# A change to a kernel

A Trainium2 kernel in Tile. Each change is traced through the code before it is run; then its result is given, and at the end why.

## The inputs

From the reference program:

~~~python
D_MODEL = 2048
BATCH = 1
SEQ = 256
DEPTH = 1
DEC_BATCH = 1
DEC_SEQ = 64
PAST_LEN = 256
CHUNK = 64
D_POOL = D_MODEL // 2
POOL_WINDOWS = (2, 4, 8, 16)
N_POOL_GROUPS = len(POOL_WINDOWS)
POOL_GC = D_POOL // N_POOL_GROUPS
POOL_HIST = max(POOL_WINDOWS) - 1
HEAD_DIM = 64
N_HEADS = (D_MODEL - D_POOL) // HEAD_DIM
N_KV_HEADS = 4
GROUP = N_HEADS // N_KV_HEADS
WINDOW = 128
WIN_CHUNKS = WINDOW // CHUNK
D_Q = N_HEADS * HEAD_DIM
D_KV = N_KV_HEADS * HEAD_DIM
D_IN = D_POOL + D_Q + 2 * D_KV
D_FF = ((8 * D_MODEL + 3 * 256 - 1) // (3 * 256)) * 256
EPS = 1e-6
NEG = -1e30
kernel_name = "hymba_pool_swa_sink_stream_step"
_drawn_inputs = setup_inputs
def setup_inputs(seed: int = 0) -> dict:
    key = jax.random.key(seed)
    ks = jax.random.split(key, 20)
    n = jax.random.normal
    f32 = jnp.float32
    def gain(k):
        return 1.0 + 0.02 * n(k, (DEPTH, D_MODEL), f32)
    return {
        "x_prompt": n(ks[0], (BATCH, SEQ, D_MODEL), f32),
        "x_sample": n(ks[1], (DEC_BATCH, DEC_SEQ, D_MODEL), f32),
        "cache_k": n(ks[2], (DEPTH, DEC_BATCH, WINDOW, N_KV_HEADS, HEAD_DIM), f32),
        "cache_v": n(ks[3], (DEPTH, DEC_BATCH, WINDOW, N_KV_HEADS, HEAD_DIM), f32),
        "state_pool": n(ks[4], (DEPTH, DEC_BATCH, POOL_HIST, D_POOL), f32),
        "g_mix_pre": gain(ks[5]),
        "w_in": n(ks[6], (DEPTH, D_MODEL, D_IN), f32) * D_MODEL ** -0.5,
        "pool_w": n(ks[7], (DEPTH, N_POOL_GROUPS, POOL_GC, POOL_GC), f32) * POOL_GC ** -0.5,
        "pool_scale": 1.0 + 0.02 * n(ks[8], (DEPTH, D_POOL), f32),
        "attn_sinks": 0.5 * n(ks[9], (DEPTH, N_HEADS), f32),
        "w_out": n(ks[10], (DEPTH, D_MODEL, D_MODEL), f32) * D_MODEL ** -0.5,
        "g_mix_post": gain(ks[11]),
        "g_ffn_pre": gain(ks[12]),
        "w_gate": n(ks[13], (DEPTH, D_MODEL, D_FF), f32) * D_MODEL ** -0.5,
        "w_up": n(ks[14], (DEPTH, D_MODEL, D_FF), f32) * D_MODEL ** -0.5,
        "w_down": n(ks[15], (DEPTH, D_FF, D_MODEL), f32) * D_FF ** -0.5,
        "g_ffn_post": gain(ks[16]),
    }
def setup_inputs(seed=0):
    import zlib
    import numpy as np
    out = dict(_drawn_inputs(seed))
    spreads = {}
    factors = {'g_mix_pre': 2.74,
     'pool_scale': 3.675,
     'attn_sinks': 64.0,
     'g_mix_post': 3.53,
     'g_ffn_pre': 3.482,
     'g_ffn_post': 18.075}
    for name, (base, spread) in spreads.items():
        noise = np.random.default_rng([zlib.crc32(name.encode()), seed]).standard_normal(out[name].shape)
        drawn = base * np.exp(spread * noise) if base else spread * noise
        out[name] = __import__('jax').numpy.asarray(drawn.astype(out[name].dtype))
    for name, factor in factors.items():
        out[name] = (out[name] * factor).astype(out[name].dtype)
    return out
~~~

## The kernel

This version passes the check below.

~~~python
import itertools
from contextlib import ExitStack
import numpy as np
import concourse.bass as bass
import concourse.tile as tile
from concourse import mybir
from concourse.masks import make_identity
from concourse._compat import with_exitstack
F32 = mybir.dt.float32
F32R = mybir.dt.float32r
AF = mybir.ActivationFunctionType
ALU = mybir.AluOpType
AX = mybir.AxisListType
TAIL = ((0, 1, "v"), (1, 2, "g"), (3, 1, "g"), (4, 2, "p"), (6, 2, "p"), (8, 2, "v"), (10, 1, "p"), (11, 1, "p"), (12, 2, "g"), (14, 2, "v"))
LNEXP = "natural_log_exp_and_others"
P = 128
D = 2048
KT = D // P
NPR = 256
NSA = 64
T = NPR + NSA
CH = 64
HIST = 15
UW = HIST + NPR + HIST + NSA
USA = HIST + NPR + HIST
FF = 5632
NFF = FF // P
NH = NFF // 2
EPS = 1e-6
AHEAD = 2
LEAD = 2
WINS = (2, 4, 8, 16)
C_PRE, C_POST, C_FPRE, C_FPOST, C_PSC, C_SINK, C_CNT = 0, 16, 32, 48, 64, 72, 80
NPAR = C_CNT + 64
@with_exitstack
def trunk_kernel(ctx, tc, xT, wkv, wi, wo, wgu, wg, wu, wd, pw, par, ckT, cv, spT, yT, okT, ovT, ocv, ou):
    nc = tc.nc
    top = ctx.enter_context(tc.tile_pool(name="top", bufs=1))
    wp = ctx.enter_context(tc.tile_pool(name="wp", bufs=3))
    big = ctx.enter_context(tc.tile_pool(name="big", bufs=1))
    ps = ctx.enter_context(tc.tile_pool(name="ps", bufs=4, space=bass.MemoryType.PSUM))
    tmp = ctx.enter_context(tc.tile_pool(name="tmp", bufs=2))
    def bank(tag, name):
        return ps.tile([P, 512], F32, tag=tag, name=name)
    def split(raw, n, name, eng):
        hi = wp.tile([P, 1024], F32R, tag="whi", name=f"hi_{name}")
        (eng.copy if eng is nc.scalar else eng.tensor_copy)(hi[:, :n], raw[:, :n])
        lo = wp.tile([P, 1024], F32R, tag="wlo", name=f"lo_{name}")
        nc.vector.tensor_tensor(lo[:, :n], raw[:, :n], hi.bitcast(F32)[:, :n], op=ALU.subtract)
        return hi, lo
    raws, turn = [(wp, "wraw", 3)], itertools.count()
    def chunk(src, kc, name, eng=nc.scalar):
        w = src.shape[2]
        n = kc * w
        pool, tag, bufs = raws[next(turn) % len(raws)]
        raw = pool.tile([P, 1024], F32, tag=tag, name=f"raw_{name}", bufs=bufs)
        nc.sync.dma_start(raw[:, :n].rearrange("p (k w) -> p k w", k=kc), src)
        hi, lo = split(raw, n, name, eng)
        return (hi[:, :n].rearrange("p (k w) -> p k w", k=kc),
                lo[:, :n].rearrange("p (k w) -> p k w", k=kc))
    def mm3(out, wh, wl, xh, xl, start, stop):
        nc.tensor.matmul(out, wh, xh, start=start, stop=False)
        nc.tensor.matmul(out, wh, xl, start=False, stop=False)
        nc.tensor.matmul(out, wl, xh, start=False, stop=stop)
    nc.scalar.preload_act_table_set(LNEXP)
    pr = top.tile([P, NPAR], F32, name="pr")
    nc.scalar.dma_start(pr, par)
    ident = top.tile([P, P], F32, name="ident")
    make_identity(nc, ident)
    ones = top.tile([P, P], F32, name="ones")
    nc.vector.memset(ones, 1.0)
    eps = top.tile([P, 1], F32, name="eps")
    nc.vector.memset(eps, EPS)
    def keep_warm(n, name):
        w = bank("a", f"warm_{name}")
        for _ in range(n):
            nc.tensor.matmul(w[:, :P], ones, ones, start=True, stop=True)
    def col(base, i):
        return pr[:, base + i : base + i + 1]
    def rstd(parts, name):
        ss = bank("a", f"ss_{name}")
        for i, q in enumerate(parts):
            nc.tensor.matmul(ss[:, :T], ones, q, start=(i == 0), stop=(i == len(parts) - 1))
        ln = tmp320(f"ln_{name}", "sq")
        nc.scalar.activation(ln, ss[:, :T], AF.Ln, bias=eps, scale=1.0 / D)
        v = tmp320(f"v_{name}")
        nc.vector.tensor_scalar(v, ss[:, :T], 1.0 / D, EPS, op0=ALU.mult, op1=ALU.add)
        y0 = ln
        nc.scalar.activation(y0, ln, AF.Exp, scale=-0.5)
        nc.vector.scalar_tensor_tensor(v, v, -0.5, y0, op0=ALU.mult, op1=ALU.mult)
        nc.vector.tensor_tensor(v, v, y0, op=ALU.mult)
        r = top.tile([P, T], F32, name=f"r_{name}", tag="r")
        nc.vector.scalar_tensor_tensor(r, v, 1.5, y0, op0=ALU.add, op1=ALU.mult)
        return r
    def scaled_split(hi, lo, src, g):
        nc.scalar.activation(hi, src, AF.Copy, scale=g)
        nc.vector.scalar_tensor_tensor(lo, src, g, hi.bitcast(F32), op0=ALU.mult, op1=ALU.subtract)
    def tmp320(name, tag="ev", bufs=3):
        return tmp.tile([P, T], F32, tag=tag, name=name, bufs=bufs)
    x = big.tile([P, KT, T], F32, tag="C", name="x")
    h1 = [big.tile([P, 2, 4, T], F32R, tag=f"A{i}", name=f"h1_{i}") for i in range(4)]
    def h1s(k):
        return h1[k // 4][:, 0, k % 4, :], h1[k // 4][:, 1, k % 4, :]
    keep_warm(9, "0")
    kv = [bank("g", f"kv_{m}") for m in range(4)]
    for k0, n in ((0, 1), (1, 1)) + tuple((k, 2) for k in range(2, KT, 2)):
        nc.sync.dma_start(x[:, k0 : k0 + n, :], xT[:, k0 : k0 + n, :])
        for k in range(k0, k0 + n):
            nc.scalar.activation(h1s(k)[0], x[:, k, :], AF.Copy, scale=col(C_PRE, k))
        wh, wl = chunk(wkv[:, k0 : k0 + n, :], n, f"kv{k0}", eng=nc.vector if k0 == 0 else nc.scalar)
        for k in range(k0, k0 + n):
            hh, hl = h1s(k)
            nc.vector.scalar_tensor_tensor(hl, x[:, k, :], col(C_PRE, k), hh.bitcast(F32),
                                           op0=ALU.mult, op1=ALU.subtract)
            for i, (ws, xs) in enumerate(((wh, hh), (wh, hl), (wl, hh))):
                for m in range(4):
                    nc.tensor.matmul(kv[m][:, :T], ws[:, k - k0, m * P : (m + 1) * P], xs,
                                     start=k == 0 and i == 0, stop=k == KT - 1 and i == 2)
    acc = top.tile([P, T], F32, name="acc0", tag="acc")
    for k in range(KT):
        if k == 0:
            nc.gpsimd.tensor_tensor(acc, x[:, 0, :], x[:, 0, :], op=ALU.mult)
        else:
            sq = tmp320(f"sqx{k}", "sq")
            nc.gpsimd.tensor_tensor(sq, x[:, k, :], x[:, k, :], op=ALU.mult)
            nc.gpsimd.tensor_tensor(acc, acc, sq, op=ALU.add)
    actx = ExitStack()
    at = actx.enter_context(tc.tile_pool(name="at", bufs=1))
    def gemm(specs, xs, evac, tag="g", kt=KT, ck=8, between=(), accs=None, first=True, last=True):
        accs = accs or [bank(tag[i % len(tag)], f"acc_{s[1]}") for i, s in enumerate(specs)]
        for c0 in range(0, kt, ck):
            n = min(ck, kt - c0)
            parts = [chunk(src(c0, n), n, f"{nm}_{c0}") for src, nm in specs]
            for step in between[c0 // ck : c0 // ck + 1]:
                for fn in step:
                    fn()
            for i, (wh, wl) in enumerate(parts):
                for k in range(n):
                    xh, xl = xs(c0 + k)
                    mm3(accs[i][:, :T], wh[:, k, :], wl[:, k, :], xh, xl,
                        first and c0 + k == 0, last and c0 + k == kt - 1)
        for i in range(len(specs)):
            evac(i, accs[i])
    q = big.tile([P, 2, 5, 8, CH], F32R, tag="C", name="q")
    def win(m):
        return lambda c, n: wi[m, :, c : c + n, :]
    def q_evac(i):
        def evac(_, acc):
            z = tmp320(f"z_{i}")
            nc.vector.tensor_tensor(z, acc[:, :T], r0, op=ALU.mult)
            zc = z.rearrange("p (c n) -> p c n", n=CH)
            nc.scalar.copy(q[:, 0, :, i, :], zc)
            nc.vector.tensor_tensor(q[:, 1, :, i, :], zc, q.bitcast(F32)[:, 0, :, i, :], op=ALU.subtract)
        return evac
    def q_tile(i, tag="g", between=()):
        gemm([(win(i), f"q{i}")], h1s, q_evac(i), tag=tag, between=between)
    first_q = {}
    def q_first(i):
        gemm([(win(i), f"q{i}")], h1s, lambda _, acc: first_q.update({i: acc}), tag="a")
    q_first(0)
    r0 = rstd([acc], "0")
    q_first(1)
    kT = at.tile([P, 2, 2, 512], F32R, name="kT")
    kraw = at.tile([P, 2, P], F32, name="kraw", tag="win", bufs=2)
    nc.sync.dma_start(kraw, ckT)
    cvr = at.tile([P, 2, 2, CH], F32, name="cvr", tag="win", bufs=2)
    nc.sync.dma_start(cvr, cv)
    nc.vector.memset(kT.bitcast(F32)[:, :, :, 448:512], 0.0)
    nc.scalar.copy(kT[:, 0, :, 320:448], kraw)
    nc.vector.tensor_tensor(kT[:, 1, :, 320:448], kraw, kT.bitcast(F32)[:, 0, :, 320:448], op=ALU.subtract)
    nc.scalar.dma_start(okT[:, :, 128:192], kraw[:, :, 64:128])
    nc.scalar.dma_start(ocv, cvr[:, 1])
    nsink = at.tile([P, 8], F32, name="nsink")
    nc.vector.tensor_scalar(nsink, pr[:, C_SINK : C_SINK + 8], -1.0, None, op0=ALU.mult)
    kvf = at.tile([P, 4, T], F32, name="kvf", tag="dd")
    kf, vf = kvf[:, 0:2, :], kvf[:, 2:4, :]
    for a in range(2):
        nc.vector.tensor_tensor(kf[:, a, :], kv[a][:, :T], r0, op=ALU.mult)
        nc.scalar.copy(kT[:, 0, a, :T], kf[:, a, :])
        nc.vector.tensor_tensor(kT[:, 1, a, :T], kf[:, a, :], kT.bitcast(F32)[:, 0, a, :T], op=ALU.subtract)
    for a in range(2):
        nc.vector.tensor_tensor(vf[:, a, :], kv[2 + a][:, :T], r0, op=ALU.mult)
    nc.scalar.dma_start(okT[:, :, 0:128], kf[:, :, 128:256])
    nc.scalar.dma_start(okT[:, :, 192:256], kf[:, :, 256:320])
    nc.scalar.dma_start(ovT, vf[:, :, 128:320])
    halves = (slice(0, CH), slice(CH, P))
    vb = big.tile([P, 7, 2, 2, P], F32R, tag="X", name="vb")
    for e in range(2):
        nc.gpsimd.memset(vb.bitcast(F32)[halves[e], :, :, :, halves[1 - e]], 0.0)
        for c in range(2):
            nc.scalar.copy(vb[halves[e], 5 + c, 0, :, halves[e]], cvr[halves[e], c])
            nc.vector.tensor_tensor(vb[halves[e], 5 + c, 1, :, halves[e]], cvr[halves[e], c],
                                    vb.bitcast(F32)[halves[e], 5 + c, 0, :, halves[e]], op=ALU.subtract)
    flat = kvf.rearrange("p m t -> p (m t)")
    for w in range(-1, 5):
        n = P if w < 4 else CH
        vt = bank("a", f"vt_{w}")
        for a in range(2):
            t0 = (2 + a) * T + CH * w
            nc.tensor.transpose(vt[:n, a * P : (a + 1) * P], flat[:, t0 : t0 + n], ident)
        vv = vt[:, : 2 * P].rearrange("p (a f) -> p a f", a=2)
        for e in range(2):
            if 0 <= w + e <= 4:
                src = vv[halves[e], :, halves[e]]
                nc.scalar.copy(vb[halves[e], w + e, 0, :, halves[e]], src)
                nc.vector.tensor_tensor(vb[halves[e], w + e, 1, :, halves[e]], src,
                                        vb.bitcast(F32)[halves[e], w + e, 0, :, halves[e]], op=ALU.subtract)
    for i in range(2):
        q_evac(i)(0, first_q[i])
    u = {}
    def u_group(g):
        ug = at.tile([P, 2, UW], F32, tag="u", name=f"u_{g}", bufs=2)
        u[g] = ug
        nc.gpsimd.memset(ug[:, :, 0:HIST], 0.0)
        nc.sync.dma_start(ug[:, :, HIST + NPR : USA], spT[:, 2 * g : 2 * g + 2, :])
    def u_tile(i, between=()):
        ug = u[i // 2][:, i % 2, :]
        def evac(_, acc):
            nc.vector.tensor_tensor(ug[:, HIST : HIST + NPR], acc[:, :NPR], r0[:, :NPR], op=ALU.mult)
            nc.vector.tensor_tensor(ug[:, USA:UW], acc[:, NPR:T], r0[:, NPR:T], op=ALU.mult)
        gemm([(win(8 + i), f"u{i}")], h1s, evac, between=between)
    M = [big.tile([P, 2, 4, T], F32R, tag=f"B{i}", name=f"M_{i}") for i in range(4)]
    chunks = (
        (0, 0, 0, (0,)),
        (64, 0, 0, (0, 1)),
        (128, 0, 0, (0, 1, 2)),
        (192, 0, 64, (1, 2, 3)),
        (256, 256, 0, (4, 5, 6)),
    )
    def attend_s(c, a):
        q0, w0, v0, blocks = chunks[c]
        nb = len(blocks)
        vs = slice(v0, v0 + CH * nb)
        nm = f"{c}_{a}"
        S = []
        for e in range(2):
            s = bank("a", f"S_{nm}_{e}")
            S.append(s.rearrange("p (j n) -> p j n", j=2))
            rows = slice(64 * e, 64 * e + 64)
            for j in range(2):
                i0 = 4 * a + 2 * j
                lh, ll = (q[rows, hl, c, i0 : i0 + 2, :].rearrange("p i n -> p (i n)") for hl in range(2))
                kh, kl = (kT[rows, hl, a, w0 : w0 + 256] for hl in range(2))
                o = s[:, 256 * j : 256 * j + 256]
                nc.tensor.matmul(o, lh, kh, start=True, stop=False)
                nc.tensor.matmul(o, lh, kl, start=False, stop=False)
                nc.tensor.matmul(o, ll, kh, start=False, stop=True)
        st = at.tile([P, 5, 4], F32, tag="st", name=f"st_{nm}", bufs=2)
        mx, ng, den, sk = st[:, 0], st[:, 1], st[:, 2], st[:, 3]
        ns = nsink[:, 4 * a : 4 * a + 4]
        pt = at.tile([P, 2, 3, 2, CH], F32, tag="P", name=f"P_{nm}", bufs=2)
        for e in range(2):
            nc.vector.reduce_max(mx[:, 2 * e : 2 * e + 2], S[e][:, :, vs], axis=AX.X)
        nc.vector.scalar_tensor_tensor(ng, mx, -0.125, ns, op0=ALU.mult, op1=ALU.min)
        nc.vector.tensor_tensor(sk, ng, ns, op=ALU.subtract)
        for e in range(2):
            for j in range(2):
                g = 2 * e + j
                nc.scalar.activation(pt[:, j, :nb, e, :], S[e][:, j, vs].rearrange("p (n k) -> p n k", k=CH),
                                     AF.Exp, bias=ng[:, g : g + 1], scale=0.125, accum_out=den[:, g : g + 1])
        nc.scalar.activation(sk, sk, AF.Exp)
        nc.vector.tensor_tensor(den, den, sk, op=ALU.add)
        nc.vector.reciprocal(den, den)
        for e in range(2):
            for j in range(2):
                g = 2 * e + j
                nc.vector.tensor_scalar(pt[:, j, :nb, e, :], pt[:, j, :nb, e, :], den[:, g : g + 1], None,
                                        op0=ALU.mult)
        return pt
    def attend_t(c, a, pt):
        nb = len(chunks[c][3])
        tp = at.tile([P, 2, 3, 256], F32R, tag="PT", name=f"PT_{c}_{a}")
        flat_p = pt.rearrange("p j n e k -> p j n (e k)")
        for b0 in range(0, nb, 2):
            m = min(2, nb - b0)
            tb = bank("a", f"T_{c}_{a}_{b0}")
            for b in range(m):
                for j in range(2):
                    o = 256 * b + P * j
                    nc.tensor.transpose(tb[:, o : o + P], flat_p[:, j, b0 + b, :], ident)
            src = tb[:, : 256 * m].rearrange("p (b n) -> p b n", b=m)
            nc.scalar.copy(tp[:, 0, b0 : b0 + m, :], src)
            nc.vector.tensor_tensor(tp[:, 1, b0 : b0 + m, :], src, tp.bitcast(F32)[:, 0, b0 : b0 + m, :],
                                    op=ALU.subtract)
        return tp
    def attend_o(c, a, tp):
        q0, _, _, blocks = chunks[c]
        O = bank("a", f"O_{c}_{a}")
        for b, t in enumerate(blocks):
            vh, vl = (vb[:, t, hl, a, :] for hl in range(2))
            nc.tensor.matmul(O[:, :256], vh, tp[:, 0, b, :], start=(b == 0), stop=False)
            nc.tensor.matmul(O[:, :256], vh, tp[:, 1, b, :], start=False, stop=False)
            nc.tensor.matmul(O[:, :256], vl, tp[:, 0, b, :], start=False, stop=(b == len(blocks) - 1))
        mh, ml = (M[2 + a][:, hl, :, q0 : q0 + CH] for hl in range(2))
        ov = O[:, :256].rearrange("p (i n) -> p i n", i=4)
        nc.scalar.copy(mh, ov)
        nc.vector.tensor_tensor(ml, ov, mh.bitcast(F32), op=ALU.subtract)
    sums = {}
    def pool_win(i):
        g = i // 2
        w = WINS[g]
        s, lo = u[g][:, i % 2, :], 0
        for step in (1, 2, 4, 8):
            if step >= w:
                break
            last = 2 * step == w
            s2 = at.tile([P, UW], F32, tag="sum" if last else "win", name=f"win_{i}_{step}", bufs=2)
            lo += step
            nc.gpsimd.tensor_tensor(s2[:, lo:], s[:, lo:], s[:, lo - step : UW - step], op=ALU.add)
            s = s2
        sums[i] = s
    def pool_prep(g):
        ug = u[g]
        gs = slice(2 * g, 2 * g + 2)
        nc.scalar.dma_start(ou[:, gs, 0:HIST], ug[:, :, NPR : NPR + HIST])
        nc.scalar.dma_start(ou[:, gs, HIST:], ug[:, :, UW - HIST : UW])
        wh, wl = chunk(pw[g], 2, f"pw{g}")
        cnt = pr[:, C_CNT + 16 * g : C_CNT + 16 * g + 16]
        dd = at.tile([P, 2, 2, T], F32R, tag="dd", name=f"dd_{g}")
        for k in range(2):
            s, uk = sums[2 * g + k], ug[:, k, :]
            a, b = HIST + 16, HIST + NPR
            nc.vector.tensor_tensor(s[:, HIST:a], s[:, HIST:a], cnt, op=ALU.mult)
            nc.vector.tensor_tensor(s[:, HIST:a], s[:, HIST:a], uk[:, HIST:a], op=ALU.subtract)
            for r in (slice(a, b), slice(USA, UW)):
                nc.vector.scalar_tensor_tensor(s[:, r], s[:, r], 1.0 / WINS[g], uk[:, r],
                                               op0=ALU.mult, op1=ALU.subtract)
            for r, o in ((slice(HIST, b), slice(0, NPR)), (slice(USA, UW), slice(NPR, T))):
                nc.scalar.copy(dd[:, 0, k, o], s[:, r])
                nc.vector.tensor_tensor(dd[:, 1, k, o], s[:, r], dd.bitcast(F32)[:, 0, k, o], op=ALU.subtract)
        return g, wh, wl, dd
    def pool_mm(g, wh, wl, dd):
        for o in range(2):
            acc = bank("a", f"po_{g}_{o}")
            for k in range(2):
                sl = slice(o * P, o * P + P)
                mm3(acc[:, :T], wh[:, k, sl], wl[:, k, sl], dd[:, 0, k, :], dd[:, 1, k, :], k == 0, k == 1)
            i = 2 * g + o
            mh, ml = M[i // 4][:, 0, i % 4, :], M[i // 4][:, 1, i % 4, :]
            nc.scalar.activation(mh, acc[:, :T], AF.Copy, scale=col(C_PSC, i))
            nc.vector.scalar_tensor_tensor(ml, acc[:, :T], col(C_PSC, i), mh.bitcast(F32),
                                           op0=ALU.mult, op1=ALU.subtract)
    state = {}
    def st_s(c, a):
        return lambda: state.update({(c, a): attend_s(c, a)})
    def st_t(c, a):
        return lambda: state.update({(c, a): attend_t(c, a, state[c, a])})
    def st_o(c, a):
        return lambda: attend_o(c, a, state[c, a])
    def st_prep(g):
        return lambda: state.update({g: pool_prep(g)})
    def st_mm(g):
        return lambda: pool_mm(*state[g])
    def unit(n):
        cur = [(c, a) for a in range(2) for c in range(5)]
        first = [st_t(*cur[n - 1])] if 0 < n <= len(cur) else []
        first += [st_s(*cur[n])] if n < len(cur) else []
        return [first, [st_o(*cur[n - 1])] if 0 < n <= len(cur) else []]
    for i in range(2, 5):
        q_tile(i)
    for i in range(3):
        q_tile(5 + i, between=unit(i))
    n = 3
    for g in (3, 2, 1, 0):
        u_group(g)
        for i in (2 * g + 1, 2 * g):
            steps = unit(n)
            if i % 2 == 0 and g < 3:
                steps[0] = steps[0] + [st_prep(g + 1)]
            elif g < 2:
                steps[0] = [st_mm(g + 2)] + steps[0]
            u_tile(i, between=steps)
            pool_win(i)
            n += 1
    st_prep(0)()
    def Ms(k):
        m = M[(2, 1, 3, 0)[k // 4]]
        return m[:, 0, k % 4, :], m[:, 1, k % 4, :]
    x2 = big.tile([P, KT, T], F32, tag="X", name="x2")
    for c in range(4):
        nc.sync.dma_start(x2[:, 4 * c : 4 * c + 4, :], xT[:, 4 * c : 4 * c + 4, :])
    mix = big.tile([P, KT, T], F32, tag="C", name="mix")
    acc1 = top.tile([P, T], F32, name="acc1", tag="acc")
    last_sq = []
    def wout(m):
        return lambda c, n: wo[m, :, c : c + n, :]
    def sq_acc(m, src, acc, nm):
        if m == 0:
            nc.scalar.activation(acc, src, AF.Square)
        else:
            s = tmp320(f"sq_{nm}_{m}", "sq")
            nc.scalar.activation(s, src, AF.Square)
            if m == KT - 1:
                last_sq.append(s)
            else:
                nc.gpsimd.tensor_tensor(acc, acc, s, op=ALU.add)
    for m0 in range(0, KT, 2):
        between = ([st_mm(1)], [st_mm(0)]) if m0 == 0 else ()
        def evac(i, a, m0=m0):
            m = m0 + i
            sq_acc(m, a[:, :T], acc1, "mix")
            nc.scalar.activation(mix[:, m, :], a[:, :T], AF.Copy, scale=col(C_POST, m))
        gemm([(wout(m), f"o{m}") for m in (m0, m0 + 1)], Ms, evac, between=between)
        if m0 == 0:
            actx.close()
            fctx = ctx.enter_context(tc.tile_pool(name="ff", bufs=1))
            raws += [(fctx, "wraw2", 3)]
        if m0 == 2:
            pf = fctx.tile([P, 2, 2, AHEAD, T], F32R, tag="A4", name="pf")
            for i, src in enumerate((x2, mix)):
                for k in range(AHEAD):
                    scaled_split(pf[:, i, 0, k, :], pf[:, i, 1, k, :], src[:, k, :], col(C_FPRE, k))
    ahead = chunk(wgu[:, 0:AHEAD, :], AHEAD, "gu0")
    r1 = rstd([acc1, last_sq.pop()], "1")
    h2 = [big.tile([P, 2, 4, T], F32R, tag=f"B{i}", name=f"h2_{i}") for i in range(4)]
    gu = [bank("ga"[m // 2], f"gu_{m}") for m in range(4)]
    qd = [bank("agga"[m], f"qd_{m}") for m in range(4)]
    wh, wl = ahead
    for i, accs in enumerate((gu, qd)):
        for m in range(4):
            sl = slice(m * P, m * P + P)
            for k in range(AHEAD):
                mm3(accs[m][:, :T], wh[:, k, sl], wl[:, k, sl], pf[:, i, 0, k, :], pf[:, i, 1, k, :],
                    k == 0, i == 1 and k == AHEAD - 1)
    qr = fctx.tile([P, 4, T], F32, tag="A5", name="qr")
    order = (*range(AHEAD, KT), *range(AHEAD))
    def residual(n):
        k = order[n]
        t = tmp320(f"t_{k}")
        nc.vector.tensor_tensor(t, mix[:, k, :], r1, op=ALU.mult)
        eng = nc.vector if n < 2 or k % 2 == 0 else nc.gpsimd
        return eng.tensor_tensor(x2[:, k, :], x2[:, k, :], t, op=ALU.add)
    for n in range(LEAD):
        residual(n)
    for n, k in enumerate(order):
        if n + LEAD < KT:
            added = residual(n + LEAD)
        if k >= AHEAD and k % 2 == 0:
            wh, wl = chunk(wgu[:, k : k + 2, :], 2, f"gu{k}")
        hh, hl = h2[k // 4][:, 0, k % 4, :], h2[k // 4][:, 1, k % 4, :]
        scaled_split(hh, hl, x2[:, k, :], col(C_FPRE, k))
        nc.scalar.activation(mix[:, k, :], x2[:, k, :], AF.Square)
        if n >= KT - 4:
            m = n - KT + 4
            nc.vector.tensor_tensor(qr[:, m, :], qd[m][:, :T], r1, op=ALU.mult)
        if k >= AHEAD:
            for m in range(4):
                sl = slice(m * P, m * P + P)
                mm3(gu[m][:, :T], wh[:, k % 2, sl], wl[:, k % 2, sl], hh, hl, False, k == KT - 1)
    with tc.issue_after(added.ins):
        for k in range(1, KT):
            nc.gpsimd.tensor_tensor(mix[:, 0, :], mix[:, 0, :], mix[:, k, :], op=ALU.add)
    def h2s(k):
        return h2[k // 4][:, 0, k % 4, :], h2[k // 4][:, 1, k % 4, :]
    def wgs(n):
        return lambda c, l: wg[n, :, c : c + l, :]
    def wus(n):
        return lambda c, l: wu[n, :, c : c + l, :]
    acc3 = top.tile([P, T], F32, name="acc3", tag="acc")
    r2 = last_sig = None
    for half in range(2):
        s = [big.tile([P, 2, 4, T], F32R, tag=f"A{i}", name=f"s{half}_{i}") for i in range(4)]
        s += [fctx.tile([P, 2, 4, T], F32R, tag="A4", name=f"s{half}_4"),
              fctx.tile([P, 2, 2, T], F32R, tag="A5", name=f"s{half}_5")]
        def ss(k):
            return s[k // 4][:, 0, k % 4, :], s[k // 4][:, 1, k % 4, :]
        def evac_gu(n, ag, au, extra=None):
            nm = f"{half}_{n}"
            g = tmp320(f"g_{nm}", "ev")
            uu = fctx.tile([P, T], F32, tag="ev2", name=f"u_{nm}", bufs=2)
            for i, (o, acc) in enumerate(((g, ag), (uu, au))):
                src = acc[:, :T]
                if extra is not None:
                    nc.vector.tensor_tensor(o, src, extra[:, i, :], op=ALU.add)
                    src = o
                nc.vector.tensor_tensor(o, src, r2, op=ALU.mult)
            sg = fctx.tile([P, T], F32, tag="sg", name=f"sg_{nm}", bufs=2)
            nonlocal last_sig
            last_sig = nc.scalar.activation(sg, g, AF.Sigmoid)
            nc.gpsimd.tensor_tensor(g, g, uu, op=ALU.mult)
            nc.vector.tensor_tensor(g, g, sg, op=ALU.mult)
            sh, sl = ss(n)
            nc.scalar.copy(sh, g)
            nc.vector.tensor_tensor(sl, g, sh.bitcast(F32), op=ALU.subtract)
        def gate_up(b):
            held = []
            gemm([(wgs(b), f"g{b}"), (wus(b), f"u{b}")], h2s, lambda i, a: held.append(a), tag="ga")
            return held
        n0 = 0
        if half == 0:
            held = gate_up(0)
            r2 = rstd([mix[:, 0, :]], "2")
            evac_gu(0, gu[0], gu[1], qr[:, 0:2, :])
            evac_gu(1, gu[2], gu[3], qr[:, 2:4, :])
            evac_gu(2, *held)
            n0 = 3
            f = big.tile([P, KT, T], F32, tag="C", name="f")
        for n in range(n0, NH):
            evac_gu(n, *gate_up(half * NH + n - 2))
        if half:
            with tc.issue_after(last_sig.ins):
                nc.scalar.preload_act_table_set(LNEXP)
        for m in range(KT):
            def evac(_, a, m=m):
                if m == KT - 1:
                    if half:
                        sq_acc(m, a[:, :T], acc3, "f")
                        nc.scalar.activation(f[:, m, :], a[:, :T], AF.Copy, scale=col(C_FPOST, m))
                elif half == 0:
                    nc.scalar.copy(f[:, m, :], a[:, :T])
                else:
                    nc.vector.tensor_tensor(f[:, m, :], f[:, m, :], a[:, :T], op=ALU.add)
                    sq_acc(m, f[:, m, :], acc3, "f")
                    nc.scalar.activation(f[:, m, :], f[:, m, :], AF.Copy, scale=col(C_FPOST, m))
            if m == KT - 1 and half == 0:
                held = bank("g", "acc_last")
            gemm([((lambda c, l, m=m: wd[half, m, :, c : c + l, :]), f"d{half}_{m}")], ss, evac, kt=NH,
                 tag="ag"[m % 2], accs=[held] if m == KT - 1 else None,
                 first=half == 0 or m < KT - 1, last=half == 1 or m < KT - 1)
    r3 = rstd([acc3, last_sq.pop()], "3")
    plan = TAIL
    pre = {}
    for k, n, how in plan:
        for j in range(k, k + n):
            if how == "p":
                pre[j] = bank("ga"[len(pre) % 2], f"y_{j}")
                nc.tensor.matmul(pre[j][:, :T], ident, x2[:, j, :], start=True, stop=False)
    keep_warm(6, "3")
    for k, n, how in plan:
        fk = f[:, k : k + n, :]
        rb = r3[:, None, :].to_broadcast([P, n, T])
        nc.vector.tensor_tensor(fk, fk, rb, op=ALU.mult)
        if how == "p":
            for j in range(k, k + n):
                nc.tensor.matmul(pre[j][:, :T], ident, f[:, j, :], start=False, stop=True)
                nc.scalar.copy(f[:, j, :], pre[j][:, :T])
        else:
            eng = nc.gpsimd if how == "g" else nc.vector
            eng.tensor_tensor(fk, fk, x2[:, k : k + n, :], op=ALU.add)
        nc.sync.dma_start(yT[:, k : k + n, :], fk)
_OUTS = {"yT": (P, KT, T), "okT": (P, 2, 256), "ovT": (P, 2, 192), "ocv": (P, 2, 64), "ou": (P, 8, 2 * HIST)}
def _head_order():
    order = []
    for a in range(2):
        for i in range(4):
            for h in (4 * (2 * a) + i, 4 * (2 * a + 1) + i):
                order.extend(range(64 * h, 64 * h + 64))
    return np.array(order)
def kernel(x_prompt, x_sample, cache_k, cache_v, state_pool, g_mix_pre, w_in, pool_w, pool_scale,
           attn_sinks, w_out, g_mix_post, g_ffn_pre, w_gate, w_up, w_down, g_ffn_post):
    import concourse.bacc as _bacc
    from concourse.bass_utils import run_bass_kernel_spmd as _run
    A = np.asarray
    def tiles(w):
        K, N = w.shape
        return w.reshape(K // P, P, N // P, P).transpose(2, 1, 0, 3)
    def vec(g, n):
        return A(g).reshape(n, P).T
    heads = _head_order()
    xt = np.concatenate([A(x_prompt)[0], A(x_sample)[0]], axis=0).T.reshape(KT, P, T).transpose(1, 0, 2)
    win = A(w_in)[0]
    u_c, q_c, k_c, v_c = np.split(win, [1024, 2048, 2304], axis=1)
    wkv = np.concatenate([k_c, v_c], axis=1).reshape(KT, P, 512).transpose(1, 0, 2)
    wqu = tiles(np.concatenate([q_c[:, heads], u_c], axis=1))
    w_o = A(w_out)[0]
    pool_rows, attn_rows = w_o[:1024], w_o[1024:][heads]
    wot = tiles(np.concatenate([attn_rows[:512], pool_rows[512:], attn_rows[512:], pool_rows[:512]], axis=0))
    wdt = A(w_down)[0].reshape(2, NH, P, KT, P).transpose(0, 3, 2, 1, 4)
    wgt, wut = tiles(A(w_gate)[0]), tiles(A(w_up)[0])
    wgu = np.stack([wgt[0], wut[0], wgt[1], wut[1]]).transpose(1, 2, 0, 3).reshape(P, KT, 512)
    sinks = A(attn_sinks)[0].reshape(4, 2, 2)
    sk = np.concatenate([np.repeat(sinks[:, :, i].reshape(1, 8), 64, axis=0) for i in range(2)], axis=0)
    cnt = np.array([[1.0 / min(t + 1, w) for t in range(16)] for w in WINS], np.float32).reshape(1, 64)
    par = np.concatenate([vec(g_mix_pre, 16), vec(g_mix_post, 16), vec(g_ffn_pre, 16), vec(g_ffn_post, 16),
                          vec(pool_scale, 8), sk, np.repeat(cnt, P, axis=0)], axis=1)
    cvt = A(cache_v)[0, 0].reshape(2, 64, 2, 2, 64).transpose(3, 1, 0, 2, 4).reshape(P, 2, 2, 64)
    ins = {
        "xT": xt, "wkv": wkv, "wi": wqu, "wo": wot, "wgu": wgu, "wg": wgt[2:], "wu": wut[2:],
        "wd": wdt, "pw": A(pool_w)[0].reshape(4, 2, P, 256).transpose(0, 2, 1, 3), "par": par,
        "ckT": A(cache_k)[0, 0].reshape(P, 2, P).transpose(2, 1, 0), "cv": cvt,
        "spT": A(state_pool)[0, 0].reshape(HIST, 8, P).transpose(2, 1, 0),
    }
    nc = _bacc.Bacc("TRN2", target_bir_lowering=False, num_devices=1)
    arrays, args = {}, []
    for name, a in ins.items():
        a = np.ascontiguousarray(a)
        arrays[name] = a
        args.append(nc.dram_tensor(name, a.shape, F32, kind="ExternalInput").ap())
    for name, shape in _OUTS.items():
        args.append(nc.dram_tensor(name, shape, F32, kind="ExternalOutput").ap())
    with tile.TileContext(nc) as tc:
        trunk_kernel(tc, *args)
    r = _run(nc, [arrays], core_ids=[0]).results[0]
    y = r["yT"].transpose(2, 1, 0).reshape(T, D)
    kk = r["okT"].transpose(2, 1, 0).reshape(256, 4, 64)
    vv = r["ovT"].transpose(2, 1, 0).reshape(192, 4, 64)
    vc = r["ocv"].reshape(2, 64, 2, 64).transpose(1, 2, 0, 3).reshape(64, 4, 64)
    uu = r["ou"].transpose(2, 1, 0).reshape(2, HIST, 1024)
    return (y[None, :NPR], y[None, NPR:], kk[None, None, :128], vv[None, None, :128], uu[None, :1],
            kk[None, None, 128:], np.concatenate([vc, vv[128:]], axis=0)[None, None], uu[None, 1:])
~~~

## The check

Each version is built for the chip and then run in the instruction-level simulator with its race detector on. The run must end, and the outputs must be finite and agree with the reference within bounds. A version can fail by a data race, a semaphore race, a deadlock, NaN or inf, wrong values, a read of memory that it has not written, or a refusal by the build. The simulator fills memory that was never written with NaN and refuses most reads of bytes that still belong to an earlier tile. Tile gives a tile its slot at its first write; tiles of one tag take their slots in the order in which the code first writes them, while other ready work may be reordered; a deadlock over slots is found when the kernel is built.

## Change 1, to the kernel above

~~~diff
--- before.py
+++ after.py
@@ -141,16 +141,25 @@
                         first and c0 + k == 0, last and c0 + k == kt - 1)
         for i in range(len(specs)):
             evac(i, accs[i])
+    halves = (slice(0, CH), slice(CH, P))
     q = big.tile([P, 2, 5, 8, CH], F32R, tag="C", name="q")
     def win(m):
         return lambda c, n: wi[m, :, c : c + n, :]
+    def chunked(z):
+        return z.rearrange("p (c n) -> p c n", n=CH)
     def q_evac(i):
         def evac(_, acc):
             z = tmp320(f"z_{i}")
             nc.vector.tensor_tensor(z, acc[:, :T], r0, op=ALU.mult)
-            zc = z.rearrange("p (c n) -> p c n", n=CH)
-            nc.scalar.copy(q[:, 0, :, i, :], zc)
-            nc.vector.tensor_tensor(q[:, 1, :, i, :], zc, q.bitcast(F32)[:, 0, :, i, :], op=ALU.subtract)
+            zs = at.tile([P, T], F32, tag="win", name=f"zs_{i}", bufs=2)
+            hs = at.tile([P, T], F32R, tag="sum", name=f"hs_{i}", bufs=2)
+            for e, rows in enumerate(halves):
+                nc.sync.dma_start(zs[halves[1 - e]], z[rows])
+                nc.scalar.copy(q[rows, e, :, i, :], chunked(z[rows]))
+            nc.scalar.copy(hs, zs)
+            for e, rows in enumerate(halves):
+                nc.vector.tensor_tensor(q[rows, 1 - e, :, i, :], chunked(zs[rows]), chunked(hs.bitcast(F32)[rows]),
+                                        op=ALU.subtract)
         return evac
     def q_tile(i, tag="g", between=()):
         gemm([(win(i), f"q{i}")], h1s, q_evac(i), tag=tag, between=between)
@@ -160,15 +169,22 @@
     q_first(0)
     r0 = rstd([acc], "0")
     q_first(1)
-    kT = at.tile([P, 2, 2, 512], F32R, name="kT")
-    kraw = at.tile([P, 2, P], F32, name="kraw", tag="win", bufs=2)
+    kh = at.tile([P, 2, 2, 512], F32R, name="kh")
+    kl = at.tile([P, 2, 512], F32R, name="kl")
+    nc.vector.memset(kh.bitcast(F32)[:, :, :, 448:512], 0.0)
+    nc.vector.memset(kl.bitcast(F32)[:, :, 448:512], 0.0)
+    def put_k(c0, own, other):
+        c = slice(c0, c0 + own.shape[2])
+        for e, rows in enumerate(halves):
+            nc.scalar.copy(kh[rows, e, :, c], own[rows])
+            nc.vector.tensor_tensor(kl[rows, :, c], own[rows], kh.bitcast(F32)[rows, e, :, c], op=ALU.subtract)
+            nc.scalar.copy(kh[rows, 1 - e, :, c], other[rows])
+    kraw = at.tile([P, 2, 2, P], F32, name="kraw", tag="P", bufs=2)
     nc.sync.dma_start(kraw, ckT)
     cvr = at.tile([P, 2, 2, CH], F32, name="cvr", tag="win", bufs=2)
     nc.sync.dma_start(cvr, cv)
-    nc.vector.memset(kT.bitcast(F32)[:, :, :, 448:512], 0.0)
-    nc.scalar.copy(kT[:, 0, :, 320:448], kraw)
-    nc.vector.tensor_tensor(kT[:, 1, :, 320:448], kraw, kT.bitcast(F32)[:, 0, :, 320:448], op=ALU.subtract)
-    nc.scalar.dma_start(okT[:, :, 128:192], kraw[:, :, 64:128])
+    put_k(T, kraw[:, 0], kraw[:, 1])
+    nc.scalar.dma_start(okT[:, :, 128:192], kraw[:, 0, :, 64:128])
     nc.scalar.dma_start(ocv, cvr[:, 1])
     nsink = at.tile([P, 8], F32, name="nsink")
     nc.vector.tensor_scalar(nsink, pr[:, C_SINK : C_SINK + 8], -1.0, None, op0=ALU.mult)
@@ -176,14 +192,15 @@
     kf, vf = kvf[:, 0:2, :], kvf[:, 2:4, :]
     for a in range(2):
         nc.vector.tensor_tensor(kf[:, a, :], kv[a][:, :T], r0, op=ALU.mult)
-        nc.scalar.copy(kT[:, 0, a, :T], kf[:, a, :])
-        nc.vector.tensor_tensor(kT[:, 1, a, :T], kf[:, a, :], kT.bitcast(F32)[:, 0, a, :T], op=ALU.subtract)
+    ks = at.tile([P, 2, T], F32, name="ks", tag="PT")
+    for e, rows in enumerate(halves):
+        nc.sync.dma_start(ks[halves[1 - e]], kf[rows])
+    put_k(0, kf, ks)
     for a in range(2):
         nc.vector.tensor_tensor(vf[:, a, :], kv[2 + a][:, :T], r0, op=ALU.mult)
     nc.scalar.dma_start(okT[:, :, 0:128], kf[:, :, 128:256])
     nc.scalar.dma_start(okT[:, :, 192:256], kf[:, :, 256:320])
     nc.scalar.dma_start(ovT, vf[:, :, 128:320])
-    halves = (slice(0, CH), slice(CH, P))
     vb = big.tile([P, 7, 2, 2, P], F32R, tag="X", name="vb")
     for e in range(2):
         nc.gpsimd.memset(vb.bitcast(F32)[halves[e], :, :, :, halves[1 - e]], 0.0)
@@ -236,15 +253,14 @@
         for e in range(2):
             s = bank("a", f"S_{nm}_{e}")
             S.append(s.rearrange("p (j n) -> p j n", j=2))
-            rows = slice(64 * e, 64 * e + 64)
+            rows = halves[e]
+            keys = slice(w0, w0 + 256)
             for j in range(2):
                 i0 = 4 * a + 2 * j
-                lh, ll = (q[rows, hl, c, i0 : i0 + 2, :].rearrange("p i n -> p (i n)") for hl in range(2))
-                kh, kl = (kT[rows, hl, a, w0 : w0 + 256] for hl in range(2))
+                qs = q[:, e, c, i0 : i0 + 2, :].rearrange("p i n -> p (i n)")
                 o = s[:, 256 * j : 256 * j + 256]
-                nc.tensor.matmul(o, lh, kh, start=True, stop=False)
-                nc.tensor.matmul(o, lh, kl, start=False, stop=False)
-                nc.tensor.matmul(o, ll, kh, start=False, stop=True)
+                nc.tensor.matmul(o, qs, kh[:, e, a, keys], start=True, stop=False)
+                nc.tensor.matmul(o, qs[rows], kl[rows, a, keys], start=False, stop=True)
         st = at.tile([P, 5, 4], F32, tag="st", name=f"st_{nm}", bufs=2)
         mx, ng, den, sk = st[:, 0], st[:, 1], st[:, 2], st[:, 3]
         ns = nsink[:, 4 * a : 4 * a + 4]
@@ -331,7 +347,7 @@
         return g, wh, wl, dd
     def pool_mm(g, wh, wl, dd):
         for o in range(2):
-            acc = bank("a", f"po_{g}_{o}")
+            acc = bank("g", f"po_{g}_{o}")
             for k in range(2):
                 sl = slice(o * P, o * P + P)
                 mm3(acc[:, :T], wh[:, k, sl], wl[:, k, sl], dd[:, 0, k, :], dd[:, 1, k, :], k == 0, k == 1)
@@ -353,9 +369,8 @@
         return lambda: pool_mm(*state[g])
     def unit(n):
         cur = [(c, a) for a in range(2) for c in range(5)]
-        first = [st_t(*cur[n - 1])] if 0 < n <= len(cur) else []
-        first += [st_s(*cur[n])] if n < len(cur) else []
-        return [first, [st_o(*cur[n - 1])] if 0 < n <= len(cur) else []]
+        got = lambda st, m: [st(*cur[m])] if 0 <= m < len(cur) else []
+        return [got(st_s, n) + got(st_o, n - 2), got(st_t, n - 1)]
     for i in range(2, 5):
         q_tile(i)
     for i in range(3):
@@ -395,7 +410,7 @@
             else:
                 nc.gpsimd.tensor_tensor(acc, acc, s, op=ALU.add)
     for m0 in range(0, KT, 2):
-        between = ([st_mm(1)], [st_mm(0)]) if m0 == 0 else ()
+        between = ([*unit(11)[0], st_mm(1)], [st_mm(0)]) if m0 == 0 else ()
         def evac(i, a, m0=m0):
             m = m0 + i
             sq_acc(m, a[:, :T], acc1, "mix")
@@ -573,11 +588,13 @@
     cnt = np.array([[1.0 / min(t + 1, w) for t in range(16)] for w in WINS], np.float32).reshape(1, 64)
     par = np.concatenate([vec(g_mix_pre, 16), vec(g_mix_post, 16), vec(g_ffn_pre, 16), vec(g_ffn_post, 16),
                           vec(pool_scale, 8), sk, np.repeat(cnt, P, axis=0)], axis=1)
+    ck4 = A(cache_k)[0, 0].reshape(P, 2, 2, 64).transpose(2, 3, 1, 0)
+    ckt = np.stack([ck4, ck4[::-1]], axis=2).reshape(P, 2, 2, P)
     cvt = A(cache_v)[0, 0].reshape(2, 64, 2, 2, 64).transpose(3, 1, 0, 2, 4).reshape(P, 2, 2, 64)
     ins = {
         "xT": xt, "wkv": wkv, "wi": wqu, "wo": wot, "wgu": wgu, "wg": wgt[2:], "wu": wut[2:],
         "wd": wdt, "pw": A(pool_w)[0].reshape(4, 2, P, 256).transpose(0, 2, 1, 3), "par": par,
-        "ckT": A(cache_k)[0, 0].reshape(P, 2, P).transpose(2, 1, 0), "cv": cvt,
+        "ckT": ckt, "cv": cvt,
         "spT": A(state_pool)[0, 0].reshape(HIST, 8, P).transpose(2, 1, 0),
     }
     nc = _bacc.Bacc("TRN2", target_bir_lowering=False, num_devices=1)
~~~

### Trace

**1. Hunks in order.**
- `halves` moves up; `chunked` is new.
- `q_evac` adds `zs` (tag "win", 1280 B) and `hs` (tag "sum", 1280 B), two sync DMAs, and a new meaning for q's axis 1.
- `kT` becomes `kh` [P,2,2,512] and `kl` [P,2,512]. `put_k` fills them. `kraw` moves to tag "P" with shape [P,2,2,P].
- `ks` (tag "PT") takes a half-swapped copy of kf.
- `attend_s` uses two matmuls instead of three.
- `pool_mm` banks move from "a" to "g".
- `unit` becomes S(n)+O(n-2), then T(n-1). The first wout gemm gains `unit(11)[0]`.
- The host builds `ckt`.

**2. What does q hold?** For e=0, z[0:64] is sent to zs[64:128], and q[0:64, 0] gets the rounded z. For e=1, z[64:128] goes to zs[0:64], and q[64:128, 1] gets its rounding. Then `q[rows, 1 - e]` = zs[rows] − hs[rows]. With rows 64:128 (e=1) this writes q[64:128, 0], the low part of z[0:64]. So q[:,0] is hi over lo of head half 0, and q[:,1] is lo over hi of head half 1. All four (half, e) quarters are written, for each i from 0 to 7. `hs` rounds the same fp32 value through the same scalar copy as the hi part, so the residual matches.

**3. What does kh hold?** `put_k` writes kh[rows,e] from own and kh[rows,1-e] from other[rows]. `ks[halves[1 - e]]` comes from `kf[rows]`, so ks[64:128] is kf[0:64]. kh[64:128, 0] is therefore the hi of head half 0, so both halves of kh[:,e] carry the same key. The matmul over 128 rows gives hi·hi + lo·hi. The second, `qs[rows]` with `kl[rows, a, keys]`, gives hi·lo, since qs[rows] is hi. These are the three old products.

**4. Host layout.** ck4 is [e, d, a, key]. Stacking ck4[::-1] on axis 2 gives [e, d, own/other, a, key], reshaped to [128,2,2,128]. kraw[:,0] equals the old layout and kraw[:,1] holds the opposite half. `own.shape[2]` is 128 for kraw and 320 for kf, giving columns 320:448 and 0:320. Columns 448:512 are zeroed in both kh and kl. The last key window, 256:512, reads only written columns.

**5. Operand rules.** The vector subtracts take zs[rows] with hs[rows], and own[rows] with kh[rows]: both inputs start at partition 0 or both at 64, so no pair starts in different quadrants. The DMAs are SBUF to SBUF with the partition in dim 0. In attend_s each e has its own bank. Could the 128-row matmul and the 64-row one collide in that bank as different row tiles? The full tile occupies every row group, including those of the 64-row one, so the two are not disjoint concurrent tiles; TensorE also completes matmuls in program order. The start of j=1 clears bits of the bank after j=0 has both its products, and nothing is added to j=0 later. That is harmless.

**6. The attention pipeline.** cur has ten entries.
- unit(0): S0.
- unit(1): S1, then T0.
- unit(2): S2, O0, then T1.
- unit(5): S5, O3, then T4. S5 is the first with a=1 and needs q 4..7, all traced before the u loop.
- unit(10): O8, then T9.
- unit(11)[0]: O9.

`state[c,a]` is pt at T and tp at O, in the right order. PT has one buffer: tp(n-1) is written in the second step of unit n and read by O(n-1) in the first step of unit n+1, before T(n) writes. P has two: pt(n-1) is still live while pt(n) is written, and pt(n-2) is already read. kraw precedes all pt, and ks precedes all tp.

**7. Does O9 come soon enough?** It writes M[3] for c=4. `Ms` uses M[2] and M[1] for k 0..7, and M[3] and M[0] for 8..15. O9 runs in between[0], and M[0] is complete after st_mm(0) in between[1], before the chunk-1 matmuls. `actx.close()` follows the gemm, so no at tile is used after it.

**8. x2 against vb, both tag "X".** The x2 DMAs are now traced before O9, the last reader of vb. Is this a cycle? The release of vb depends on all its accessors, O9 included, so x2 waits for O9. O9 needs tp(9), vb, an "a" bank and M[3]. None of these comes from x2 or from the wo chunks loaded after it on the sync queue. The wait ends.

**9. PSUM slots.** "g" has 4 banks. In the first wout gemm the first writes are po_1_0, po_1_1, acc_o0, acc_o1, po_0_0, po_0_1. While po_0 is written, the two accumulators and two po banks are live, which is exactly four. po_1 drains through scalar and vector without needing wo. In the u loop, st_mm(3) at i=3 writes po_3 before acc_u3; its dd and weights come from prep(3) at i=4. "a" carries S (2), O (1), T (2); the two S banks of a step are evacuated together, and none waits for a bank of a later step.

**10. Weight and dd slots.** At the end pw1, pw0 and o0_0 fill the three whi slots, and o1_0 waits for st_mm(1). That needs dd_1, pw1 and "g" banks released in the u loop. Nothing in st_mm(1) waits for o1_0, dd_0 or x2, so the chain opens.

**11. "win" and "sum".** The order is cvr, zs_0..zs_7, then pool windows; hs_0..hs_7, then pool sums. cvr is freed by the ocv DMA and the vb copies. Each zs is freed by `hs` and the two subtracts. zs_i's DMA needs z_i, whose gemm uses chunks loaded earlier. For `zs` and `hs` there is no inversion.

**12. Space, in bytes per partition, padded to 32.**
- top: 576+512+512+32+1280+1280 = 4192.
- wp: 9·4096 = 36864.
- big: 20480 (C) + 40960 (A) + 20480 (X) + 40960 (B) = 122880.
- tmp: 6·1280 = 7680. Subtotal 171616.
- at: kh 8192, kl 4096, win 2816, nsink 32, dd 5120, u 5632, st 192, P 6144, PT 6144, sum 2816 = 41184.

The total is 212800 against 208 KiB = 212992, which leaves 192 bytes. kraw (2048) fits in P's 3072, ks (2560) in PT's 6144, and zs and hs (1280) in 1408. It fits, though any builder constants come out of the 192 bytes; those lines are not printed. The ff pool, 32768, is smaller than at.

**13. Weighing.** Values, order and slots all close. The riskiest new access is x2's DMA over vb while O9 is still to come, closed by the release that depends on every accessor of vb. The remaining doubt is the 192-byte margin. The forecast is that the version passes.

Verdict before the run: it passes the check (chance of passing: 80 in 100).

### Result

The version passed the check.

## Why change 1 passed

A near version read memory that it had not written, or went out of bounds:

~~~text
RuntimeError: Attempt to read data for sbuf tensor M_3_681 (id: 91) accessed memory that's partially uninitialized
~~~

From that version to this one:

~~~diff
--- before.py
+++ after.py
@@ -411,5 +411,5 @@
                 nc.gpsimd.tensor_tensor(acc, acc, s, op=ALU.add)
     for m0 in range(0, KT, 2):
-        between = ([st_mm(1)], [st_mm(0)]) if m0 == 0 else ()
+        between = ([*unit(11)[0], st_mm(1)], [st_mm(0)]) if m0 == 0 else ()
         def evac(i, a, m0=m0):
             m = m0 + i
~~~

The attention pipeline now runs `got(st_o, n - 2)`, so output n-2 comes in unit n. The q and u loops call `unit(0)` to `unit(10)`. Unit 10 yields O8 and then T9, and nothing there issues O9. O9 is `attend_o(4, 1, ...)`, the only writer of `M[3][:, hl, :, 256:320]`, both hi and lo.

The near version kept `([st_mm(1)], [st_mm(0)])`. The first w_out gemm reached `Ms(8)` to `Ms(11)`, which are M[3], with those 64 columns never written. Its message names `M_3_681` as "partially uninitialized", which fits: q0 0 to 192 had been written. The message names the tensor but not the reader, so a w_out matmul is the likely one.

This version places `*unit(11)[0]` in `between[0]`. `gemm` runs that step before the chunk-0 matmuls, which read M[2] and M[1]. M[3] is first read in chunk 1. `attend_o` also runs before `actx.close()`, while its PT tile still exists.

The deciding rule, that unwritten bytes may as a rule not be read, comes from the check and the message. The placement comes from the code.

On a chip. No chip run of this version is shown, and a pass in the simulator leaves that open.

The trace in hindsight. The forecast was right. Steps 6 and 7 decided it: O9 falls in `unit(11)[0]` and writes M[3] before the chunk-1 matmuls. Recounted: ten entries in `cur`, calls 0 to 10 before w_out, M[3] at k 8 to 11, 212800 bytes against about 208 KiB. The result settles two points for the build: the narrow margin in step 12 holds, and the wait in step 8, where the x2 DMAs are traced before O9 reads vb, does not deadlock. Step 8 rested on the release depending on all accessors, including one traced later. Step 7 did not say that omitting O9 would leave M[3] columns 256 to 320 unwritten, which the near run shows.

To carry over. When a software pipeline's stage is moved one unit later, count the units the loops really call, and check that the last item's final stage is issued after them and before the first read of its output and before its pool closes.
